# A change to a kernel

A Trainium2 kernel in raw Bass. Each change is traced through the code before it is run; then its result is given, and at the end why.

## The inputs

From the reference program:

~~~python
D_MODEL = 1024
BATCH = 1
SEQ = 512
DEPTH = 2
N_EVEN = (DEPTH + 1) // 2
N_ODD = DEPTH // 2
ALPHA = (2 * DEPTH) ** 0.25
BETA = (8 * DEPTH) ** -0.25
LN_EPS = 1e-5
SC_WIDTH = D_MODEL
SC_KERNEL = 3
SSM_INNER = D_MODEL
SSM_HEADDIM = 64
SSM_HEADS = SSM_INNER // SSM_HEADDIM
SSM_GROUPS = 2
SSM_STATE = 128
SSM_CONV = 4
SSM_CHUNK = 128
SSM_XBC = SSM_INNER + 2 * SSM_GROUPS * SSM_STATE
MIX0_IN = 3 * SC_WIDTH + SSM_INNER + SSM_XBC + SSM_HEADS
MIX0_OUT = SC_WIDTH + SSM_INNER
FOX_HEADS = 16
FOX_HEADDIM = D_MODEL // FOX_HEADS
FOX_WIDTH = FOX_HEADS * FOX_HEADDIM
FOX_IN = 3 * FOX_WIDTH + FOX_HEADS
FOX_BLOCK = 128
D_FF = 2816
FFN_KERNEL = 3
N_MIXERS = 2
N_ATTN_LAYERS = (DEPTH + N_MIXERS - 1) // N_MIXERS
N_GMLP_LAYERS = DEPTH // N_MIXERS
HEAD_DIM = 64
N_HEADS = D_MODEL // HEAD_DIM
N_KV_HEADS = N_HEADS // 4
KV_GROUP = N_HEADS // N_KV_HEADS
Q_WIDTH = N_HEADS * HEAD_DIM
KV_WIDTH = N_KV_HEADS * HEAD_DIM
QKV_WIDTH = Q_WIDTH + 2 * KV_WIDTH
GRID_W = 64
def setup_inputs(seed=0):
    out = dict(first_inputs(seed))
    for name, value in second_inputs(seed + 1).items():
        if name != "x":
            out[name + "_2"] = value
    return out
def setup_inputs(seed=0):
    import zlib
    import numpy as np
    out = dict(_drawn_inputs(seed))
    spreads = {}
    factors = {'ssm_conv_b': 8.0,
     'ssm_d': 3.624,
     'ssm_norm_g': 8.0,
     'ffn_conv_b': 8.0,
     'norm1_g_2': 3.237,
     'attn_q_norm_g_2': 8.0,
     'attn_k_norm_g_2': 8.0,
     'gmlp_b_in_2': 8.0,
     'gmlp_ln_g_2': 5.559,
     'gmlp_ln_b_2': 44.852,
     'gmlp_b_s_2': 5.918}
    for name, (base, spread) in spreads.items():
        noise = np.random.default_rng([zlib.crc32(name.encode()), seed]).standard_normal(out[name].shape)
        drawn = base * np.exp(spread * noise) if base else spread * noise
        out[name] = __import__('jax').numpy.asarray(drawn.astype(out[name].dtype))
    for name, factor in factors.items():
        out[name] = (out[name] * factor).astype(out[name].dtype)
    return out
~~~

## The kernel

This version passes the check below. Parts that the changes do not touch are left out, as marked.

~~~python
from contextlib import ExitStack
import numpy as np
import concourse.bass as bass
from concourse import mybir
F32 = mybir.dt.float32
F32R = mybir.dt.float32r
ALU = mybir.AluOpType
ACT = mybir.ActivationFunctionType
AX = mybir.AxisListType
P = 128
T = 512
NT = T // P
D = 1024
KD = D // P
HALF = 512
UNIT = 1024
RING = 4
# ... lines 18 to 20 left out
HD = 64
# ... lines 22 to 24 left out
GM_GROUPS = 16
# ... lines 26 to 41 left out
UNITS = [("xbc", 12), ("z", 8), ("scp", 16), ("scb", 8), ("out0", 16), ("up0", 44), ("dn0", 22),
         ("fqk", 16), ("fv", 8), ("fo", 8), ("up1", 44), ("dn1", 22), ("qkv", 12), ("o", 8),
         ("mu0", 32), ("md0", 32), ("gv", 24), ("gu", 24), ("go", 24), ("mu1", 32), ("md1", 32)]
U0 = {}
_n = 0
for _name, _k in UNITS:
    U0[_name] = _n
    _n += _k
TOTAL_UNITS = _n
NUNITS = dict(UNITS)
END = {k: U0[k] + NUNITS[k] for k in U0}
JIT = [("out0", 8), ("dn0", 11), ("fo", 4), ("dn1", 11), ("o", 4), ("md0", 16), ("go", 12), ("md1", 16)]
PAIRS = dict(JIT)
A0 = {}
_n = 0
for _name, _k in JIT:
    A0[_name] = _n
    _n += 2 * _k
# ... lines 60 to 63 left out
XT0 = [0]
for _q in range(8):
    XT0.append(XT0[-1] + (12 if _q in PARTED else 16 if _q == 4 else 8))
EV0 = [_n - 8 for _n in XT0]
PART = (slice(0, 256), slice(256, 512))
# ... lines 69 to 74 stand in the diff
TOK_AT, CUMS_AT = (0, 1, 2), 3
R_AT = (4, 9, 14, 19)
CB_AT = (5, 10, 15, 20)
# ... lines 78 to 109 left out
def build_in(ctx, nc, a, out):
# ... lines 111 to 116 left out
    def at(name, shape, offset, dt=F32):
        return nc.alloc_sbuf_tensor_at(name, shape, dt, offset=offset)
# ... lines 119 to 124 left out
    raw = take("raw", [P, RING, UNIT])
    whi = take("whi", [P, RING, UNIT], F32R)
    wlo = take("wlo", [P, RING, UNIT], F32R)
# ... lines 128 to 136 left out
    arena_at = cursor[0]
# ... lines 138 to 172 left out
    wf_raw = arena("wf_raw", [P, KD, 16], 84)
# ... lines 174 to 184 left out
    ssd_sq = arena("ssd_sq", [P, 2, HALF], 32)
    xdt = arena("xdt", [P, D], 40)
    xdd = arena("xdd", [P, D], 44)
# ... lines 188 to 193 stand in the diff
    gate_rows = nc.dram_tensor("gate_rows", (4, D), F32, kind="Internal").ap()
    hid_ff = arena("hid_ff", [P, NFF, T], 0)
    gt = arena("gt", [P, 2, T], 44)
# ... lines 197 to 202 left out
    qk_at = lambda name, kb: at(name, [P, KD, T], arena_at + 1024 * kb, F32R)
    qhi, qlo, khi, klo = qk_at("qhi", 0), qk_at("qlo", 16), qk_at("khi", 32), qk_at("klo", 48)
    vtok = arena("vtok", [P, NT, D], 64)
    cumx = at("cumx", [P, T], arena_at + 1024 * 80, F32R)
    ident_r = scratch("ident_r", [P, P], 16, F32R)
    cmask_r = scratch("cmask_r", [P, P], 17, F32R)
    oT1 = arena("oT1", [P, KD, T], 16)
    rinv_t = scratch("rinv_t", [P, T], 18)
    rdup = at("rdup", [P, NT, P], arena_at + 1024 * 84)
# ... lines 212 to 215 left out
    oT2 = arena("oT2", [P, KD, T], 24)
# ... lines 217 to 238 left out
    wsraw = actmem("wsraw", [P, GM_GROUPS, P], 0)
# ... lines 240 to 245 left out
    w_hi, w_lo = sem("w_hi"), sem("w_lo")
    unit_done = sem("unit_done")
# ... lines 248 to 255 left out
    res_add, gated = sem("res_add"), sem("gated")
# ... lines 257 to 259 left out
    nrm_done, xt_tp, xt_ev, xt_hi, xt_lo = (
        sem("nrm_done"), sem("xt_tp"), sem("xt_ev"), sem("xt_hi"), sem("xt_lo"))
# ... lines 262 to 274 left out
    ada_acc, mod_tp, mod_sum, mod_done = sem("ada_acc"), sem("mod_tp"), sem("mod_sum"), sem("mod_done")
# ... lines 276 to 291 left out
    ws_in, bs_in, ws_tp, ws_ev, rs_mm, rs_ev, gm_mm, gm_k, gm_z, gm_uv = (
        sem(n) for n in ("ws_in", "bs_in", "ws_tp", "ws_ev", "rs_mm", "rs_ev", "gm_mm", "gm_k", "gm_z", "gm_uv"))
# ... lines 294 to 315 left out
    for b, items in enumerate(blocks):
# ... lines 317 to 349 left out
    def wait_raw(eng, start, e, j):
        s = (start + j) % RING
        if isinstance(e, int):
            eng.wait_ge(raw_in[s], 16 * ((start + e) // RING + 1))
        else:
            eng.wait_ge(raw_in[s], (e - j) * 4 + 16 * ((start + j) // RING + 1))
# ... lines 356 to 369 left out
    def sp_load(sp, start, e, j, src, dst):
        u = start + e
        s = (start + j) % RING
        if not isinstance(u, int):
            sp.wait_ge(w_lo, e + (start - RING + 1))
        elif u >= RING:
            sp.wait_ge(w_lo, u - RING + 1)
# ... lines 377 to 400 left out
    def sp_pairs(sp, name, w, c_even, c_odd, n):
        start = U0[name]
        def body(i):
            for j in range(RING):
# ... lines 405 to 407 left out
                sp.wait_ge(w_lo, i * RING + (start + j - RING + 1))
# ... lines 409 to 423 left out
    def _(sp):
# ... lines 425 to 443 left out
        with sp.Fori(0, 6) as h:
            for j in range(4):
                s = (start + j) % RING
                at_col = sp_value(sp, h * HALF + GM_HALF)
                sp.wait_ge(w_lo, h * 4 + (start + j - RING + 1))
# ... lines 449 to 454 left out
        sp.wait_ge(res_add, 60)
        sp.dma_start(y_out[:, :, 0:HALF], xres[:, :, 0:HALF]).then_inc(out_in, 16)
        for t in range(NT):
            sp.wait_ge(res_add, 60 + t + 1)
# ... lines 459 to 461 left out
    def _(pool):
        def lo_part(u, j):
            pool.wait_ge(w_hi, u + 1)
            pool.tensor_tensor(wlo[:, j], raw[:, j], whi[:, j].bitcast(F32), ALU.subtract).then_inc(w_lo, 1)
        def rope_q1():
            n = 0
            def step(ins):
                nonlocal n
                ins.then_inc(q1_step, 1)
                n += 1
            heads8 = lambda x: x.rearrange("p (h d) -> p h d", d=HD)
            pair = lambda x: x.rearrange("p (h d e) -> p h d e", d=HD // 2, e=2)
            for t in range(NT):
                pool.wait_ge(q1_copied, t + 1)
                pool.tensor_tensor(sqb[:, t], q1raw[:, t], q1raw[:, t], ALU.mult).then_inc(q1_sq, 1)
            pool.wait_ge(q_sum, 15)
            for t in range(NT):
                tabs = gcs[:, 0, t, 1].rearrange("p (d e) -> p d e", e=2)
                if t:
                    pool.wait_ge(q1_step, n)
                step(pool.tensor_tensor(heads8(qn[:]), heads8(q1raw[:, t]),
                                        hsum[:, 2, t].unsqueeze(2).to_broadcast([P, 8, HD]), ALU.mult))
                pool.wait_ge(q1_step, n)
                step(pool.tensor_tensor(heads8(ra[:]), heads8(qn[:]),
                                        gcs[:, 0, t, 0].unsqueeze(1).to_broadcast([P, 8, HD]), ALU.mult))
                for e in range(2):
                    step(pool.tensor_tensor(pair(rb[:])[:, :, :, e], pair(qn[:])[:, :, :, 1 - e],
                                            tabs[:, :, e].unsqueeze(1).to_broadcast([P, 8, HD // 2]), ALU.mult))
# ... lines 490 to 511 stand in the diff
            act.wait_ge(unit_done, e + (start - RING + 1))
        elif u >= RING:
            act.wait_ge(unit_done, u - RING + 1)
        act.activation(whi[:, s], raw[:, s], ACT.Copy).then_inc(w_hi, 1)
    AHEAD = 3
    def a_parts(name, m):
        first = 2 * PAIRS[name] - 3
        if name == DEEP and first <= m < first + 2:
            return ahi2[:, m - first], alo2[:, m - first]
# ... lines 521 to 528 left out
    def act_table(act):
        act.wait_ge(consts_in, 32)
        act.wait_ge(tab_tp, 1)
        act.activation(tab[:, 0:4 * P], ps[:, 0, :], ACT.Copy).then_inc(tab_ready, 1)
        act.wait_ge(tab_tp, 2)
        act.activation(tab[:, 4 * P:6 * P], ps[:, 1, 0:2 * P], ACT.Copy).then_inc(tab_ready, 1)
        act.wait_ge(small_in, 16 * 5)
        act.activation(wf_hi_t[:], wf_raw[:], ACT.Copy).then_inc(wf_hi, 1)
# ... lines 537 to 541 left out
    def act_xt_part(act, q, scale, bias, h, cols=PART):
        c = cols[h]
        for k in range(4):
            act.wait_ge(xt_tp, XT0[q] + 4 * h + k + 1)
            act.activation(ps[:, k, c], ps[:, k, c], ACT.Identity, scale=scale(k), bias=bias(k)).then_inc(xt_ev, 1)
    def act_xt(act, q, scale, bias, k0=0):
        n = XT0[q + 1] - 8
        for k in range(k0, KD):
            act.wait_ge(xt_tp, n + k + 1)
            act.activation(ps[:, k % 4], ps[:, k % 4], ACT.Identity, scale=scale(k), bias=bias(k)).then_inc(xt_ev, 1)
    def act_xbc(act):
        S = U0["xbc"]
# ... lines 554 to 574 left out
    def act_narrow(act, q):
        act.wait_ge(narrow_mm, q + 1)
        act.activation(narrow[0:16], ps[0:16, 1], ACT.Copy).then_inc(narrow_ev, 1)
    def act_soft_exp(act, s_dve, s_act):
        act.wait_ge(s_dve, 3)
        act.activation(sm[:, 3], sm[:, 2], ACT.Exp, scale=-1.0).then_inc(s_act, 1)
# ... lines 581 to 583 left out
    def act_fv(act):
        S = U0["fv"]
        for e in range(8):
            act_whi(act, S + AHEAD, e, e % RING)
            if e == 6:
                act.activation(ident_r[:], ident, ACT.Copy).then_inc(mask_ready, 1)
                act.activation(cmask_r[:], cmask, ACT.Copy).then_inc(mask_ready, 1)
    def act_z(act):
        S = U0["z"]
# ... lines 593 to 609 left out
    def act_mix(act):
        S = U0["scp"]
        for v in range(MIX):
            act_whi(act, S + AHEAD, v, v % 4)
            if v < 16 and v % 2:
# ... lines 615 to 618 left out
                act.activation(hb[:, b], ps[:, bank_f(v)], ACT.Copy).then_inc(sc_h, 1)
# ... lines 620 to 623 left out
    def act_ssd_at(act, v):
        if v in TOK_AT:
            for g in range(4 * v, 4 * v + 4, 2):
                t, r = divmod(g, 3)
                act.wait_ge(tok_tp, g + 1)
                if r < 2:
                    act.activation(xs_tok[:, t, r * HALF:(r + 1) * HALF], ps[:, g % 4], ACT.Copy).then_inc(tok_ev_a, 1)
                else:
                    act.activation(b_tok[:, t], ps[:, g % 4, 0:256], ACT.Copy).then_inc(tok_ev_a, 1)
# ... lines 633 to 637 left out
        if v in R_AT:
# ... lines 639 to 647 left out
            for g in range(2):
                m = mbuf[:, 8 * g:8 * g + 8]
                act.wait_ge(ssd_d, 16 * c + 8 * g + 8)
                act.activation(m, m, ACT.Exp, scale=-1.0).then_inc(ssd_e, 1)
# ... lines 652 to 657 left out
    def act_out0_head(act, split, step):
        act.wait_ge(scb_done, 8)
        act.wait_ge(gt_sq, 8)
        act.activation(mv[:], sumsq[:], ACT.Sqrt, scale=1.0 / HALF, bias=eps_ln[:, 0:1]).then_inc(gt_std, 1)
        step(2, 2, 0, 0)
        step(3, 3, 0, 0)
        for k in range(KD):
            act.wait_ge(gt_tp, k + 1)
            act.activation(ya_yb[:, 8 + k], ps[:, 4 + k % 4], ACT.Copy, scale=col("normg", k)).then_inc(gt_ev, 1)
        act.wait_ge(gt_ev, 8)
    def act_first_splits(act, src):
        for m in range(2):
            act.activation(ahi[:, m], src[:, 2 * m:2 * m + 2], ACT.Copy).then_inc(a_hi, 1)
    def act_jit(act, name, src, after_h0=None, last=False, head=None):
        H, S, A = PAIRS[name], U0[name], A0[name]
        def split(m0, e, j, k0):
            k = k0 + e
            x = src[:, 2 * k:2 * k + 2] if isinstance(k, int) else src[:, bass.ds(e * 2 + 2 * k0, 2)]
            act.activation(ahi[:, (m0 + j) % 2], x, ACT.Copy).then_inc(a_hi, 1)
        def step(m0, k0, e, j, whi_too=True):
            if whi_too:
                act_whi(act, S + m0 + 1, e, j)
            act.wait_ge(unit_done, e + (S + m0 - 1))
            split(m0, e, j, k0)
        first = 2
        if head:
            head(act, split, step)
            first = 4
# ... lines 686 to 688 left out
        run(act, H - first, lambda e, j: step(first, first, e, j))
# ... lines 690 to 696 left out
        if name == DEEP:
            def deep_split(m):
                k = m - H
                act.activation(a_parts(name, m)[0], src[:, 2 * k:2 * k + 2], ACT.Copy).then_inc(a_hi, 1)
            deep_split(2 * H - 3)
            deep_split(2 * H - 2)
            act_whi(act, S, 2 * H - 2, 2 * H - 2)
            act_whi(act, S, 2 * H - 1, 2 * H - 1)
# ... lines 705 to 710 stand in the diff
        act.activation(warm[:, n:n + 1], eps_ln[:, 0:1], ACT.Sqrt)
    def load_gb(act, dst, g_ap, b_ap):
        act.dma_start(dst[:, 0], g_ap.to_broadcast([P, D])).then_inc(gb_in, 16)
        act.dma_start(dst[:, 1], b_ap.to_broadcast([P, D])).then_inc(gb_in, 16)
    def act_ln_std(act, r, t):
        act.wait_ge(aggr_done, NT * r + t + 1)
# ... lines 717 to 728 stand in the diff
            act.activation(nrm[:, t, c], xres[:, t, c], ACT.Identity, scale=rstd[:, t:t + 1], bias=rstd2[:, t:t + 1]
                           ).then_inc(nrm_done, 1)
        norm(2, 0)
# ... lines 732 to 736 left out
        act_xt_part(act, r + 1, scale, bias, 1)
        norm(2, 1)
        norm(3, 1)
        act_xt(act, r + 1, scale, bias, 4)
    def act_ffn(act, L):
        S, FA, FD = U0[f"up{L}"], 66 * L, 110 * L
        for lo, hi, ada in FFN_PARTS:
            if lo == 10:
                act_first_splits(act, hid_ff)
# ... lines 746 to 752 stand in the diff
                    if ada:
                        for s in range(2):
                            if lo == 0:
                                act.wait_ge(xt_lo, XT0[2 * L + 2])
                            if lo or b:
                                act.wait_ge(ada_acc, i * 4 + (32 * L + 2 * b + s - 1))
                            act.dma_start(adaraw[s][:], w_ada[L][:, bass.ds(i, 1), 2 * b + s]).then_inc(ada_in[s], 16)
                    act_whi(act, S + AHEAD, i * RING + 2 * b + 1, 2 * b + 1)
                    act.wait_ge(unit_done, i * RING + (S + 2 * b + 2))
                    if lo:
                        act.wait_ge(ff_dve, i * 10 + (FD + 5 * b - 5))
                    act.activation(ut[:, b], ps[:, bank_f(2 * b + 1)], ACT.Identity, scale=col(f"cw{L}_2u", pr),
# ... lines 765 to 767 left out
    def act_fox_qk(act):
        S = U0["fqk"]
        for e in range(16):
            dst, scale = (qhi, HD ** -0.5) if e < 8 else (khi, 1.0)
            act_whi(act, S + AHEAD, e, e % RING)
            act.wait_ge(unit_done, S + e + 1)
            act.activation(dst[:, e % 8], ps[:, bank_f(e)], ACT.Copy, scale=scale).then_inc(fqk_hi, 1)
# ... lines 775 to 780 left out
    def act_attn(act, A, ptb, causal, hook=None, build=None):
        B, G = 64 * A, 32 * A
        def p_out(w):
# ... lines 784 to 790 left out
            act.activation(ptb[:, z, 0:N], ps[:, TBANK, 0:N], ACT.Copy).then_inc(at_pt_a, 1)
# ... lines 792 to 810 left out
            act.activation(nrm[:, t, h * HALF:(h + 1) * HALF], xres[:, t, h * HALF:(h + 1) * HALF], ACT.Square,
                           accum_out=sumsq[:, t, h:h + 1]).then_inc(sq_done, 1)
    def act_rms_std(act, s, t, scale, bias):
# ... lines 814 to 819 stand in the diff
            act.wait_ge(res_add, 8 * r + 4 + t + 1)
            act.wait_ge(sq_done, 8 * s + t)
            act.activation(nrm[:, t, HALF:], xres[:, t, HALF:], ACT.Square, accum_out=sumsq[:, t, 1:2]).then_inc(sq_done, 1)
            act.wait_ge(sq_done, 8 * s + t + 1)
            act_rms_std(act, s, t, 1.0 / D, mv[:, t, 1:2])
        def norm(t, h):
            c = slice(h * HALF, (h + 1) * HALF)
            act.wait_ge(rms_rstd, 4 * s + t + 1)
# ... lines 828 to 841 stand in the diff
        norm(3, 1)
        act_xt(act, r + 1, norm_scale(s), norm_shift(s), 4)
    def act_double_tail(act, r, name):
# ... lines 845 to 851 left out
        def norm(t, h):
            c = slice(h * HALF, (h + 1) * HALF)
            act.wait_ge(rms_rstd, t + 1)
            act.activation(nrm[:, t, c], xres[:, t, c], ACT.Copy, scale=rstd2[:, t:t + 1]).then_inc(nrm_done, 1)
        def parts(i):
            act_xt_part(act, 4, norm_scale(0), norm_shift(0), i, DOUBLE_PART)
# ... lines 858 to 865 left out
        act_next_whi(act, name, 0)
        parts(0)
# ... lines 868 to 881 left out
    def act_qkv(act):
        S = U0["qkv"]
# ... lines 884 to 886 left out
        for e in range(13):
            if e < 12:
                act_whi(act, S + AHEAD, e, e % 4)
            if e in (4, 8):
# ... lines 891 to 897 left out
                if hh == 0:
                    for t in range(NT):
                        act.activation(v2[:, t], ps[:, b0 + t, 256:512], ACT.Copy).then_inc(v_ev, 1)
# ... lines 901 to 903 left out
        for j in range(K_BUILDS):
            act.wait_ge(bd_tp, j + 1)
            act.activation(kT[:, j], ps[:, j], ACT.Copy).then_inc(bd_ev_a, 1)
        act.wait_ge(unit_done, END["qkv"])
        for t in range(NT):
            act.activation(q1raw[:, t], ps[:, 4 + t], ACT.Copy).then_inc(q1_copied, 1)
    def act_q1_std(act):
        act.wait_ge(q_sum, 14)
        act.activation(hsum[:, 1], hsum[:, 0], ACT.Sqrt, scale=1.0 / HD, bias=eps_ln[:, 1:2]).then_inc(q_std, 1)
    def act_build_at(act, g):
        p = g // 4 + 1
        if g % 4 == 0 and Q_FIRST <= p < 8:
            act.wait_ge(bd_tp, K_BUILDS + p + 1)
            act.activation(qT[:, p], ps[:, RBANK], ACT.Copy, scale=HD ** -0.5).then_inc(bd_ev_a, 1)
# ... lines 918 to 920 left out
    def act_mlp(act, L):
        S = U0[f"mu{L}"]
        def unit(e, j):
            act_whi(act, S + AHEAD, e, j)
            act.wait_ge(unit_done, e + (S + 1))
            v = e + (32 * L - 1)
            if not isinstance(v, int) or v > 0:
                act.wait_ge(mlp_done, v)
            act.activation(relu[:, j % 2], ps[:, bank_f(j)], ACT.Relu).then_inc(relu_done, 1)
# ... lines 930 to 937 left out
    def act_gv(act):
        S = U0["gv"]
# ... lines 940 to 949 left out
        for e in range(25):
            if e < 24:
                act_whi(act, S + AHEAD, e, e % 4)
            if e == 2:
                for b in range(4):
                    act.wait_ge(ws_tp, b + 1)
                    act.activation(wsT[:, 4 * b:4 * b + 4], ps[:, b], ACT.Copy).then_inc(ws_ev, 1)
            if e == 3:
                for b in range(4):
                    act.wait_ge(rs_mm, b + 1)
                    act.activation(rs_b[:, 4 * b:4 * b + 4], ps[:, b], ACT.Copy).then_inc(rs_ev, 1)
# ... lines 961 to 970 left out
    def act_gu(act):
        S = U0["gu"]
# ... lines 973 to 989 left out
    def gate_head(s):
        def head(act, split, step):
# ... lines 992 to 1001 left out
            act.wait_ge(unit_done, U0[("o", "md0", "go", "md1")[s]])
# ... lines 1003 to 1005 left out
    def _(act):
# ... lines 1007 to 1011 left out
        act.activation(ccol[:], tab[:, TAB["c"]:TAB["c"] + KD], ACT.Silu).then_inc(prep, 1)
# ... lines 1013 to 1023 left out
        act.activation(wf_hi_t[:], wf_raw[:], ACT.Copy).then_inc(wf_hi, 1)
        act_fox_qk(act)
        act_fv(act)
        def beside_fox(g):
            if g == EARLY:
                act.wait_ge(unit_done, END["fv"])
                for t in range(2):
                    act.activation(vtok[:, t, HALF:], ps[:, 4 + t], ACT.Copy).then_inc(fv_ev_a, 1)
# ... lines 1032 to 1054 left out
        for s, (name, src) in enumerate((("o", oT2), ("md0", hid_mlp), ("go", vg), ("md1", hid_mlp))):
            if name == "md0":
# ... lines 1057 to 1063 left out
            def squares(h, r=r, s=s):
                act_square(act, s + 1, h, lambda t: act.wait_ge(res_add, 8 * r + 4 * h + t + 1))
            if name == "md1":
                act_jit(act, name, src, last=True, head=gate_head(s))
# ... lines 1068 to 1075 stand in the diff
        for k in range(KD):
            dve.wait_ge(xt_tp, k + 1)
            dve.tensor_copy(xhi[:, k], ps[:, k % 4]).then_inc(xt_hi, 1)
            dve.wait_ge(xt_hi, k + 1)
            dve.tensor_tensor(xlo[:, k], ps[:, k % 4], xhi[:, k].bitcast(F32), ALU.subtract).then_inc(xt_lo, 1)
    def dve_xt_part(dve, q, h, cols=PART, ks=range(4)):
        c = cols[h]
        for k in ks:
            dve.wait_ge(xt_ev, EV0[q] + 4 * h + k + 1)
            dve.tensor_copy(xhi[:, k, c], ps[:, k, c]).then_inc(xt_hi, 1)
            dve.wait_ge(xt_hi, XT0[q] + 4 * h + k + 1)
            dve.tensor_tensor(xlo[:, k, c], ps[:, k, c], xhi[:, k, c].bitcast(F32), ALU.subtract).then_inc(xt_lo, 1)
    def dve_xt(dve, q, ks=range(4, KD)):
        n = XT0[q + 1] - XT0[q] - 8
        for k in ks:
            dve.wait_ge(xt_ev, EV0[q] + n + k + 1)
            dve.tensor_copy(xhi[:, k], ps[:, k % 4]).then_inc(xt_hi, 1)
            dve.wait_ge(xt_hi, XT0[q] + n + k + 1)
            dve.tensor_tensor(xlo[:, k], ps[:, k % 4], xhi[:, k].bitcast(F32), ALU.subtract).then_inc(xt_lo, 1)
    def dve_xbc(dve):
        with dve.Fori(0, 3) as i:
# ... lines 1097 to 1148 left out
    def dve_mix(dve):
        S = U0["scp"]
# ... lines 1151 to 1242 left out
    def dve_first_splits(dve, name, src):
        for m in range(2):
            dve.wait_ge(a_hi, A0[name] + m + 1)
            dve.tensor_tensor(alo[:, m], src[:, 2 * m:2 * m + 2], ahi[:, m].bitcast(F32), ALU.subtract).then_inc(a_lo, 1)
    def dve_jit(dve, name, src, after_h0, head=None, head_at=2, done=0):
        H, A = PAIRS[name], A0[name]
        def step(m0, k0, e, j):
# ... lines 1250 to 1252 left out
            dve.tensor_tensor(alo[:, s], x, ahi[:, s].bitcast(F32), ALU.subtract).then_inc(a_lo, 1)
        first = done
        if head:
# ... lines 1256 to 1258 left out
            first = head_at
# ... lines 1260 to 1265 left out
        else:
            run(dve, H - 5, lambda e, j: step(H + 2, 2, e, j))
            for m in range(2 * H - 3, 2 * H):
                hi, lo = a_parts(name, m)
                dve.wait_ge(a_hi, A + m + 1)
                dve.tensor_tensor(lo, src[:, 2 * (m - H):2 * (m - H) + 2], hi.bitcast(F32), ALU.subtract).then_inc(a_lo, 1)
    def wait_tile(eng, r, name, t):
        if t < NT - 1:
            eng.wait_ge(tile_done, 3 * r + t + 1)
        else:
            eng.wait_ge(unit_done, END[name])
    def dve_ln_tile(dve, r, h, t):
        x = xres[:, t, h * HALF:(h + 1) * HALF]
        n = 8 * r + 4 * h + t + 1
        dve.scalar_tensor_tensor(x, x, ALPHA, ps[:, 4 * h + t], ALU.mult, ALU.add).then_inc(res_add, 1)
        dve.wait_ge(res_add, n)
        dve.bn_stats(stats[:, t, h], x).then_inc(stat_done, 1)
    def dve_ln_half0(dve, r, name):
        dve.wait_ge(unit_done, U0[name] + PAIRS[name])
# ... lines 1285 to 1288 left out
    def dve_ln_moments(dve, r, name, t):
        wait_tile(dve, r, name, t)
        dve_ln_tile(dve, r, 1, t)
        dve.wait_ge(stat_done, 8 * r + 4 + t + 1)
        dve.bn_aggr(mv[:, t], stats[:, t, 0:2].rearrange("p a b -> p (a b)")).then_inc(aggr_done, 1)
# ... lines 1294 to 1297 left out
    def dve_ln_tail(dve, r, name):
        def norm(t, h):
            c = slice(h * HALF, (h + 1) * HALF)
            dve.tensor_scalar(nrm[:, t, c], xres[:, t, c], mv[:, t, 0:1], rstd[:, t:t + 1], ALU.subtract, ALU.mult
# ... lines 1302 to 1305 left out
        dve_ln_moments(dve, r, name, 0)
        dve_ln_moments(dve, r, name, 1)
# ... lines 1308 to 1310 left out
        dve_ln_moments(dve, r, name, 2)
        for t in range(2):
            negative(t)
# ... lines 1314 to 1338 stand in the diff
            dve.scalar_tensor_tensor(xres[:, t], xres[:, t], mv[:, t, 0:1], gb3[:, 0], ALU.subtract, ALU.mult
                                     ).then_inc(res_mul, 1)
            dve.wait_ge(res_mul, NT * r + t + 1)
            dve.scalar_tensor_tensor(xres[:, t], xres[:, t], rstd[:, t:t + 1], gb3[:, 1], ALU.mult, ALU.add
                                     ).then_inc(res_done, 1)
        def inverse(t):
            dve.wait_ge(rms_std, t + 1)
            dve.reciprocal(rstd2[:, t:t + 1], std2[:, t:t + 1]).then_inc(rms_rstd, 1)
        dve.wait_ge(gb_in, 32 * (r + 1))
        for t in range(NT):
            if t == 3:
                dve_xt_part(dve, 4, 0, DOUBLE_PART)
                inverse(2)
            dve_ln_moments(dve, r, name, t)
            if 0 < t < 3:
                inverse(t - 1)
            affine(t)
        dve_xt_part(dve, 4, 1, DOUBLE_PART, ks=(0, 1))
        inverse(3)
        dve_xt_part(dve, 4, 1, DOUBLE_PART, ks=(2, 3))
        dve_xt_part(dve, 4, 2, DOUBLE_PART)
    def resid_steps(dve, r):
        def scale(t):
            dve.tensor_tensor(xres[:, t], nrm[:, t], gb[:, 0], ALU.mult).then_inc(res_mul, 1)
# ... lines 1363 to 1369 left out
        for lo, hi, ada in FFN_PARTS:
# ... lines 1371 to 1410 left out
    def dve_fox_lo(dve, e):
        hi, lo, scale = (qhi, qlo, HD ** -0.5) if e < 8 else (khi, klo, 1.0)
# ... lines 1413 to 1429 left out
    def dve_fv(dve, h, tiles):
        dve.wait_ge(unit_done, U0["fv"] + 4 * h + 4)
# ... lines 1432 to 1469 left out
    def dve_gated_tile(dve, s, h, t):
# ... lines 1471 to 1473 left out
        dve.tensor_tensor(xres[:, t, c], part, xres[:, t, c], ALU.add).then_inc(res_add, 1)
    def dve_gated_half0(dve, s, name):
        dve.wait_ge(unit_done, U0[name] + PAIRS[name])
# ... lines 1477 to 1479 left out
    def dve_rms_tail(dve, s, name):
        def inverse(t):
            dve.wait_ge(rms_std, 4 * (s + 1) + t + 1)
            dve.reciprocal(rstd[:, t:t + 1], std2[:, t:t + 1]).then_inc(rms_rstd, 1)
            dve.wait_ge(rms_rstd, 4 * (s + 1) + t + 1)
# ... lines 1485 to 1492 left out
        tile(0)
        tile(1)
        for t in range(2):
# ... lines 1496 to 1506 stand in the diff
        for t in range(NT):
            wait_tile(dve, 4 + s, name, t)
            dve_gated_tile(dve, s, 1, t)
    def dve_qkv(dve):
        n = 0
        dve.wait_ge(qkg_in, 48)
        dve.wait_ge(xt_lo, XT0[5])
# ... lines 1514 to 1568 left out
    def dve_mlp(dve, L):
        def unit(e, j):
            dve.wait_ge(relu_done, e + (32 * L + 1))
            dve.scalar_tensor_tensor(hid_mlp[:, bass.ds(e, 1)], ps[:, bank_f(j):bank_f(j) + 1], 0.0,
                                     relu[:, j % 2:j % 2 + 1], ALU.max, ALU.mult).then_inc(mlp_done, 1)
# ... lines 1574 to 1577 left out
    def dve_gm(dve):
        S = U0["gv"]
# ... lines 1580 to 1595 left out
        for t in range(NT):
            v = vg_part(t, 0, NGM)
            dve.tensor_scalar(v, v, mv[:, t, 0:1], rstd[:, t:t + 1], ALU.subtract, ALU.mult).then_inc(gv_nrm, 1)
# ... lines 1599 to 1627 left out
    def _(dve):
# ... lines 1629 to 1633 left out
        dve.tensor_tensor(wf_lo_t[:], wf_raw[:], wf_hi_t[:].bitcast(F32), ALU.subtract).then_inc(wf_lo, 1)
# ... lines 1635 to 1650 left out
        dve.tensor_tensor(wf_lo_t[:], wf_raw[:], wf_hi_t[:].bitcast(F32), ALU.subtract).then_inc(wf_lo, 1)
        dve_fox_hot(dve)
        scale, shift = resid_steps(dve, 1)
# ... lines 1654 to 1714 left out
        for _ in range(n):
# ... lines 1716 to 1725 left out
    def pe_xt_part(pe, q, h):
        if q == 4:
            tiles, norms = DOUBLE_TILES[h], (2, 3, 6)[h]
        else:
            tiles, norms = (2 * h, 2 * h + 1), (2, 6 if q < 4 else 5)[h]
        if h == 0:
            pe.wait_ge(res_add, 8 * q - 4)
        pe.wait_ge(nrm_done, 8 * (q - 1) + norms)
        for k in range(4):
            if h:
                pe.wait_ge(xt_lo, XT0[q] + 4 * h - 4 + k + 1)
            for t in tiles:
                ins = pe_xt_block(pe, nrm, k, t)
            ins.then_inc(xt_tp, 1)
    def pe_xt_late(pe, q, k):
        pe.wait_ge(nrm_done, 8 * q)
        pe.wait_ge(xt_lo, XT0[q + 1] - 8 + k - 3)
        for t in range(NT):
            ins = pe_xt_block(pe, nrm, k, t)
        ins.then_inc(xt_tp, 1)
    def pe_x_late(pe, k):
        pe.wait_ge(xb_in, 32)
        pe.wait_ge(xt_lo, k - 3)
# ... lines 1749 to 1751 left out
    def pe_table(pe):
        pe.wait_ge(tab_in, TAB_LOADS)
        pe.wait_ge(xt_lo, 6)
# ... lines 1755 to 1758 left out
    def pe_f(pe, name, freed, q=None, after=None):
        S, n = U0[name], NUNITS[name]
        def parts(j):
            slot = (S + j) % RING
            return (w[:, slot].rearrange("p (k n) -> p k n", k=KD) for w in (whi, wlo))
        def unit(e, j):
            pe.wait_ge(w_lo, e + (S + 1))
            wh, wl = parts(j)
            for k in range(KD):
                ins = mm3(pe, ps[:, bank_f(j)], wh[:, k], wl[:, k], xhi[:, k], xlo[:, k], k == 0, k == KD - 1)
            ins.then_inc(unit_done, 1)
        if q == 0:
            for h in range(2):
                for e in range(3):
                    if h == 0:
                        pe.wait_ge(w_lo, e + 1)
                    elif e == 2:
                        pe_table(pe)
                    wh, wl = parts(e)
                    for k in range(4 * h, 4 * h + 4):
                        if e == 0:
                            pe.wait_ge(xt_lo, k + 1)
                        ins = mm3(pe, ps[:, bank_f(e)], wh[:, k], wl[:, k], xhi[:, k], xlo[:, k], k == 0, k == KD - 1)
                    if h:
                        ins.then_inc(unit_done, 1)
                    elif e == 0:
# ... lines 1785 to 1825 stand in the diff
                pe.wait_ge(s, v)
                unit(e, e % RING)
                after(e)
        elif n // RING == 2:
            for e in range(RING, n):
                s, v = freed(1, e % RING)
                pe.wait_ge(s, v)
                unit(e, e % RING)
        else:
            with pe.Fori(1, n // RING) as i:
                for j in range(RING):
                    s, v = freed(i, j)
                    pe.wait_ge(s, v)
                    unit(i * RING + j, j)
    def pe_t_unit(pe, start, e, j, bank0, lh, ll, first, blocks=None, tiles=range(NT), done=True, mid=None):
        slot = (start + j) % RING
        pe.wait_ge(w_lo, e + (start + 1))
        wh = whi[:, slot].rearrange("p (k n) -> p k n", k=2)
        wl = wlo[:, slot].rearrange("p (k n) -> p k n", k=2)
        for k in range(2):
            if mid and k:
                mid()
            if blocks is not None:
                pe.wait_ge(xt_lo, blocks + k + 1)
            for t in tiles:
                out = ps[:, bank0 + t]
                st = first and k == 0
# ... lines 1853 to 1858 left out
    def pe_fv(pe):
        S = U0["fv"]
# ... lines 1861 to 1872 left out
    def pe_t_tail(pe, u0, a_pair, bank0, q):
        for t, i in ((0, 0), (1, 0), (0, 1), (1, 1), (2, 0), (2, 1), (3, 0), (3, 1)):
            u, s = u0 + i, (a_pair + i) % 2
            pe.wait_ge(w_lo, u + 1)
            pe.wait_ge(a_lo, a_pair + i + 1)
            wh = whi[:, u % RING].rearrange("p (k n) -> p k n", k=2)
            wl = wlo[:, u % RING].rearrange("p (k n) -> p k n", k=2)
# ... lines 1880 to 1890 left out
    def pe_t_deep(pe, name, q):
        H, S, A = PAIRS[name], U0[name], A0[name]
        for t in range(NT):
            for m in range(2 * H - 4, 2 * H):
                u = S + m
                pe.wait_ge(w_lo, u + 1)
                pe.wait_ge(a_lo, A + m + 1)
                lh, ll = a_parts(name, m)
                wh = whi[:, u % RING].rearrange("p (k n) -> p k n", k=2)
                wl = wlo[:, u % RING].rearrange("p (k n) -> p k n", k=2)
# ... lines 1901 to 1911 left out
    def pe_t_jit(pe, name, free, mid=None, head=None, q=None):
        H, S, A = PAIRS[name], U0[name], A0[name]
        for h in range(2):
            for s, v in free(h):
                pe.wait_ge(s, v)
            def unit(m0, e, j, first):
                pe.wait_ge(a_lo, e + (A + m0 + 1))
                s = (m0 + j) % 2
                pe_t_unit(pe, S + m0, e, j, 4 * h, ahi[:, s], alo[:, s], first)
# ... lines 1921 to 1946 left out
    def pe_z(pe):
        S = U0["z"]
# ... lines 1949 to 1957 left out
    def pe_mix(pe):
        S = U0["scp"]
        pe.wait_ge(z_done, 4)
        for v in range(MIX):
# ... lines 1962 to 1965 left out
            pe.wait_ge(w_lo, S + v + 1)
            wh, wl = (w[:, (S + v) % RING].rearrange("p (k n) -> p k n", k=KD) for w in (whi, wlo))
# ... lines 1968 to 2130 left out
    def pe_qkv(pe):
        S = U0["qkv"]
# ... lines 2133 to 2184 left out
    def pe_gm(pe):
        S, SU = U0["gv"], U0["gu"]
        def unit(e0, j, b, **kw):
            pe_t_unit(pe, S, e0 + j, j, 4 * b, xhi[:, 2 * j:2 * j + 2], xlo[:, 2 * j:2 * j + 2], j == 0, **kw)
# ... lines 2189 to 2199 left out
        unit(0, 0, 1, blocks=XT0[6], tiles=(0, 1), done=False)
        unit(0, 1, 1, blocks=XT0[6] + 2, tiles=(0, 1), done=False, mid=lambda: pe_xt_part(pe, 6, 1))
        pe.wait_ge(res_add, 48)
        unit(0, 0, 1, blocks=XT0[6] + 4, tiles=(2, 3))
        for k in range(4, KD):
            pe_xt_late(pe, 6, k)
        unit(0, 1, 1, blocks=XT0[6] + 6, tiles=(2, 3))
# ... lines 2207 to 2229 left out
        for e in range(NGM):
# ... lines 2231 to 2235 left out
            wh, wl = (w[:, (SU + e) % RING].rearrange("p (k n) -> p k n", k=KD) for w in (whi, wlo))
# ... lines 2237 to 2242 left out
    def _(pe):
# ... lines 2244 to 2254 left out
        pe_f(pe, "fqk", lambda i, j: (fqk_lo, i * 4 + (j - 3)), q=2,
             after=lambda e: pe_forget(pe, e))
# ... lines 2257 to 2286 left out
~~~

## The check

Each version is built for the chip and then run in the instruction-level simulator with its race detector on. The run must end, and the outputs must be finite and agree with the reference within bounds. A version can fail by a data race, a semaphore race, a deadlock, NaN or inf, wrong values, a read of memory that it has not written, or a refusal by the build. The simulator fills memory that was never written with NaN and refuses most reads of bytes that still belong to an earlier tile. The race detector takes semaphore waits and drains, with what follows from them, as order. Queue order serves between TensorE's matmuls and transposes, except in the row-tile case below; on another engine it does not order a compute instruction's write after an earlier compute instruction's read, whatever the distance. It also counts as data races, when nothing orders them, two engines on one PSUM bank and 32-partition quadrant, reads included; two matmuls from different row tiles of one tiling mode into one bank and quadrant; and two Pool instructions in which different Q7 cores both read or both write the same 16 partitions, the cores being counted from each operand's start partition. A wait on an engine's compute instruction covers its earlier compute instructions. Most reads of SBUF or PSUM bytes last written under another tensor's name are refused, padding included.

## Change 1, to the kernel above

~~~diff
--- before.py
+++ after.py
@@ -69,6 +69,9 @@
 DOUBLE_TILES = ((0, 1), (2,), (3,))
 DOUBLE_PART = (slice(0, 256), slice(256, 384), slice(384, 512))
 DEEP = "dn1"
+SPOT_KB = {"up0": (32, 36, 40, 20), "fqk": (48, 52, 56, 60), "up1": (32, 36, 40, 12), "mu0": (48, 52, 56, 60),
+           "mu1": (48, 52, 56, 60)}
+SPOTTED = [U0[_name] + _k for _name in SPOT_KB for _k in (2, 3)]
 KEEP_START = (14, 24)
 SMALL_AFTER, FORGET_AFTER, CUM_AFTER = 3, 8, 11
 MIX = 24
@@ -188,6 +191,11 @@
     y_off = arena("y_off", [P, D], 76)
     prev = arena("prev", [P, D], 80)
     cbm = arena("cbm", [P, 2, P], 84)
+    spot_hi, spot_lo = {}, {}
+    for name, kbs in SPOT_KB.items():
+        for k in range(2):
+            spot_hi[U0[name] + 2 + k] = at(f"whi_{name}_{k}", [P, UNIT], arena_at + 1024 * kbs[2 * k], F32R)
+            spot_lo[U0[name] + 2 + k] = at(f"wlo_{name}_{k}", [P, UNIT], arena_at + 1024 * kbs[2 * k + 1], F32R)
     nrm = arena("nrm", [P, NT, D], 64)
     gb = actmem("gb", [P, 2, D], 0)
     gate = scratch("gate", [P, D], 8)
@@ -490,22 +498,33 @@
                 pool.wait_ge(q1_step, n)
                 step(pool.tensor_tensor(qr[:, t, 8:16], heads8(ra[:]), heads8(rb[:]), ALU.add))
             assert n == Q1_STEPS
-        turn = END["qkv"] // RING
+        def lo_spot(u):
+            pool.wait_ge(w_hi, u + 1)
+            pool.tensor_tensor(spot_lo[u][:], raw[:, u % RING], spot_hi[u][:].bitcast(F32), ALU.subtract).then_inc(w_lo, 1)
+        def turns(first, end):
+            with pool.Fori(first, end) as i:
+                for j in range(RING):
+                    lo_part(i * RING + j, j)
+        rope_turn = END["qkv"] // RING
         assert END["qkv"] % RING == 0
-        with pool.Fori(0, turn) as i:
+        done = 0
+        for turn in sorted({u // RING for u in SPOTTED} | {rope_turn}):
+            if turn > done:
+                turns(done, turn)
             for j in range(RING):
-                lo_part(i * RING + j, j)
-        for j in range(RING - 1):
-            lo_part(END["qkv"] + j, j)
-        rope_q1()
-        lo_part(END["qkv"] + RING - 1, RING - 1)
-        with pool.Fori(turn + 1, TOTAL_UNITS // RING) as i:
-            for j in range(RING):
-                lo_part(i * RING + j, j)
+                u = turn * RING + j
+                if turn == rope_turn and j == RING - 1:
+                    rope_q1()
+                if u in SPOTTED:
+                    lo_spot(u)
+                else:
+                    lo_part(u, j)
+            done = turn + 1
+        turns(done, TOTAL_UNITS // RING)
     LAST = TOTAL_UNITS
     def act_whi(act, start, e, j):
         u, s = start + e, (start + j) % RING
-        if isinstance(u, int) and u >= LAST:
+        if isinstance(u, int) and (u >= LAST or u in SPOTTED):
             return
         wait_raw(act, start, e, j)
         if not isinstance(u, int):
@@ -705,6 +724,9 @@
             deep_split(2 * H - 1)
         if last:
             step(2 * H - 1, H - 1, 0, 0, whi_too=False)
+    def act_spot_whi(act, u):
+        wait_raw(act, u, 0, 0)
+        act.activation(spot_hi[u][:], raw[:, u % RING], ACT.Copy).then_inc(w_hi, 1)
     def act_next_whi(act, name, k):
         act_whi(act, END[name] + k, 0, 0)
     def act_sqrt_table(act, n):
@@ -717,12 +739,13 @@
         act.activation(std[:, t:t + 1], mv[:, t, 1:2], ACT.Sqrt, bias=eps_ln[:, 0:1]).then_inc(std_done, 1)
     def act_ln_tail(act, r, name, g_ap, b_ap, scale, bias):
         act_next_whi(act, name, 1)
+        act_spot_whi(act, END[name] + 2)
         act_sqrt_table(act, r)
         act_ln_std(act, r, 0)
         act_ln_std(act, r, 1)
+        act_spot_whi(act, END[name] + 3)
         act_xt_part(act, r + 1, scale, bias, 0)
         act_ln_std(act, r, 2)
-        act_next_whi(act, name, 2)
         def norm(t, h):
             c = slice(h * HALF, (h + 1) * HALF)
             act.wait_ge(neg_mean, NT * r + t + 1)
@@ -746,7 +769,8 @@
             with act.Fori(lo, hi) as i:
                 for b in range(2):
                     pr = i * 2 + b
-                    act_whi(act, S + AHEAD, i * RING + 2 * b, 2 * b)
+                    if lo or b:
+                        act_whi(act, S + AHEAD, i * RING + 2 * b, 2 * b)
                     act.wait_ge(unit_done, i * RING + (S + 2 * b + 1))
                     act.activation(gt[:, b], ps[:, bank_f(2 * b)], ACT.Identity, scale=col(f"cw{L}_2g", pr),
                                    bias=col(f"cb{L}g", pr)).then_inc(ff_act, 1)
@@ -814,6 +838,8 @@
         act.activation(std2[:, t:t + 1], sumsq[:, t, 1:2], ACT.Sqrt, scale=scale, bias=bias).then_inc(rms_std, 1)
     def act_rms_tail(act, s, r, name, early):
         act_next_whi(act, name, 1)
+        if early:
+            act_spot_whi(act, END[name] + 2)
         act_sqrt_table(act, 3 + s)
         act.wait_ge(half_sq, s)
         def square(t):
@@ -828,14 +854,16 @@
             act.activation(nrm[:, t, c], xres[:, t, c], ACT.Copy, scale=rstd[:, t:t + 1]).then_inc(nrm_done, 1)
         square(0)
         square(1)
+        if early:
+            act_spot_whi(act, END[name] + 3)
         act_xt_part(act, r + 1, norm_scale(s), norm_shift(s), 0)
-        if early:
-            act_next_whi(act, name, 2)
         square(2)
         norm(0, 1)
         norm(2, 0)
         square(3)
         norm(3, 0)
+        if name == "md0":
+            act.dma_start(wsraw[:], a["gmlp_w_s_2"][0].rearrange("g p q -> p g q")).then_inc(ws_in, 16)
         act_xt_part(act, r + 1, norm_scale(s), norm_shift(s), 1)
         norm(1, 1)
         norm(2, 1)
@@ -1068,8 +1096,6 @@
             else:
                 act_jit(act, name, src, after_h0=lambda: squares(0), head=gate_head(s))
                 act_rms_tail(act, s + 1, r, name, early=name != "md0")
-                if name == "md0":
-                    act.dma_start(wsraw[:], a["gmlp_w_s_2"][0].rearrange("g p q -> p g q")).then_inc(ws_in, 16)
                 if name == "md0":
                     act_next_whi(act, name, 2)
     def dve_x_first(dve):
@@ -1314,25 +1340,19 @@
         dve_xt_part(dve, r + 1, 0, ks=(0, 1))
         dve_ln_inverse(dve, r, 2)
         negative(2)
+        dve_ln_moments(dve, r, name, 3)
         dve_xt_part(dve, r + 1, 0, ks=(2,))
-        dve_ln_moments(dve, r, name, 3)
-        dve_xt_part(dve, r + 1, 0, ks=(3,))
         dve_ln_inverse(dve, r, 3)
         negative(3)
+        dve_xt_part(dve, r + 1, 0, ks=(3,))
         dve_xt_part(dve, r + 1, 1)
-        dve_xt(dve, r + 1, ks=(4, 5))
+        dve_xt(dve, r + 1)
         scale, shift = resid_steps(dve, r)
         dve.wait_ge(gb_in, 32 * (r + 1))
         dve.wait_ge(nrm_done, 8 * r + 8)
-        if r == 1:
-            dve_xt(dve, r + 1, ks=(6, 7))
-            return
-        scale(0)
-        dve_xt(dve, r + 1, ks=(6,))
-        scale(1)
-        dve_xt(dve, r + 1, ks=(7,))
-        scale(2)
-        scale(3)
+        if r != 1:
+            for t in range(NT):
+                scale(t)
     def dve_double_tail(dve, r, name):
         def affine(t):
             dve_ln_inverse(dve, r, t)
@@ -1496,11 +1516,12 @@
             inverse(t)
             norm(t, 0)
         tile(2)
-        dve_xt_part(dve, 5 + s, 0, ks=(0, 1, 2))
+        dve_xt_part(dve, 5 + s, 0, ks=(0, 1))
         inverse(2)
         tile(3)
+        dve_xt_part(dve, 5 + s, 0, ks=(2,))
+        inverse(3)
         dve_xt_part(dve, 5 + s, 0, ks=(3,))
-        inverse(3)
         dve_xt_part(dve, 5 + s, 1)
         dve_xt(dve, 5 + s)
     def dve_last_tail(dve, s, name):
@@ -1785,41 +1806,49 @@
                         for k in range(4, KD):
                             pe_x_late(pe, k)
         elif q is not None:
+            first = [tuple(x[:, (S + e) % RING] for x in (whi, wlo)) if e < 2 else (spot_hi[S + e], spot_lo[S + e])
+                     for e in range(RING)]
             def product(e, k, c, stop=False):
-                wh, wl = parts(e)
+                wh, wl = (x.rearrange("p (k n) -> p k n", k=KD) for x in first[e])
                 out, rh, rl = ps[:, bank_f(e), c], xhi[:, k, c], xlo[:, k, c]
                 pe.matmul(out, wh[:, k], rh, start=k == 0 and c is PART[0], stop=False, skip_group_check=True)
                 pe.matmul(out, wh[:, k], rl, start=False, stop=False, skip_group_check=True)
                 return pe.matmul(out, wl[:, k], rh, start=False, stop=stop, skip_group_check=True)
-            for h in range(2):
-                for k in range(4):
-                    pe.wait_ge(xt_lo, XT0[q] + 4 * h + k + 1)
-                    for e in range(2):
-                        if not h and k == 0:
-                            pe.wait_ge(w_lo, S + e + 1)
-                            pe.wait_ge(res_add, 8 * q - 3 + e)
-                        product(e, k, PART[h])
-                if h:
-                    for k in range(4, KD):
-                        pe_xt_late(pe, q, k)
-                for k in range(4):
-                    if not h and k == 0:
-                        pe.wait_ge(w_lo, S + 3)
-                        pe.wait_ge(res_add, 8 * q - 1)
-                    if not h and k == 2:
-                        pe_xt_part(pe, q, 1)
-                    product(2, k, PART[h])
+            for k in range(2):
+                pe.wait_ge(xt_lo, XT0[q] + k + 1)
+                for e in range(3):
+                    if k == 0:
+                        pe.wait_ge(w_lo, S + e + 1)
+                        pe.wait_ge(res_add, 8 * q - 3 + e)
+                    product(e, k, PART[0])
+            pe.wait_ge(w_lo, S + RING)
+            pe.wait_ge(res_add, 8 * q)
+            for k in range(2):
+                product(3, k, PART[0])
+            for k in range(2, 4):
+                pe.wait_ge(xt_lo, XT0[q] + k + 1)
+                for e in range(RING):
+                    product(e, k, PART[0])
+                if k == 2:
+                    pe_xt_part(pe, q, 1)
+            for k in range(4):
+                pe.wait_ge(xt_lo, XT0[q] + 4 + k + 1)
+                for e in range(RING):
+                    product(e, k, PART[1])
+                if k >= 2:
+                    pe_xt_late(pe, q, 2 * k)
+                    pe_xt_late(pe, q, 2 * k + 1)
             for k in range(4, KD):
                 pe.wait_ge(xt_lo, XT0[q] + 4 + k + 1)
-                for e in range(3):
+                for e in range(RING):
                     ins = product(e, k, slice(0, T), k == KD - 1)
                     if k == KD - 1:
                         ins.then_inc(unit_done, 1)
-            pe.wait_ge(res_add, 8 * q)
-        for e in range(0 if q is None else 3, RING):
-            unit(e, e)
-            if after:
-                after(e)
+        if q is None or q == 0:
+            for e in range(0 if q is None else 3, RING):
+                unit(e, e)
+        if after:
+            after(RING - 1)
         if after:
             for e in range(RING, n):
                 s, v = freed(e // RING, e % RING)
~~~

### Trace

1. Hunks in order.
 - `SPOT_KB`, `SPOTTED`: new unit list and arena addresses.
 - `spot_hi`/`spot_lo`: ten pairs of [P, 1024] F32R tensors, 4 KiB each, over the arena.
 - Pool: `lo_spot`, `turns`, loop over special turns; semaphores `w_hi`, `w_lo`.
 - `act_whi`: early return for spotted units.
 - `act_spot_whi`: new Act writer.
 - `act_ln_tail`, `act_rms_tail`: spots replace `act_next_whi(.., 2)`; the `wsraw` DMA moves earlier.
 - `act_ffn`: first `act_whi` guarded by `if lo or b`.
 - DVE LN and RMS tails: order of xt parts, moments and inverses; scales after `dve_xt`.
 - `pe_f`: first four units become products into banks `bank_f(0..3)`; `after(RING - 1)`.

2. Unit numbers. up0 starts at 60, fqk 126, up1 158, mu0 244, mu1 380. `SPOTTED` is 62, 63, 128, 129, 160, 161, 246, 247, 382, 383. Tails: END of out0, dn0, fo, o and go is 60, 126, 158, 244, 380, so `END[name] + 2` and `+ 3` are always keys. md0 has `early` false and END 308, not a key. dn1 uses the double tail.

3. Does Pool keep unit order? The special turns are 15, 32, 40, 59, 61, 95. `turns(0, 15)` gives units 0..59; turn 15 gives 60, 61 by `lo_part`, 62, 63 by `lo_spot`; `turns(16, 32)` follows. Turn 32 is 128, 129 spotted, then 130, 131. Turn 59 runs 236..238, then `rope_q1()`, then 239, as before. Turn 60 is one Fori trip. The end is `turns(96, 111)`, with 444 / 4 = 111. Every unit increments `w_lo` once in order.

4. Does Act count `w_hi` in order? In the tail: END+1, END+2, END+3. Next is fqk e=0, start 129, in `SPOTTED`, so it returns; e=1 is unit 130. For up0 the guard `if lo or b` must act only at i=0. The same loop has `if lo or b: act.wait_ge(ada_acc, i * 4 + ...)` and `if lo: act.wait_ge(ff_dve, ...)`, guards that fit a first part holding one trip. `FFN_PARTS` itself is left out. With one trip, b=0 is skipped (unit 63 done) and the next is S+4 = 64.
 In `act_mlp`, e must be an int at e=0 for the return to work. The guard `not isinstance(v, int) or v > 0` shows that ints do occur, and at L=0, e=0 v is -1; the calling lines are left out.

5. Raw ring. `wait_raw(act, 62, 0, 0)` asks `raw_in[2] >= 16 * 16`. The load of 62 needs `w_lo >= 59`, of 63 `w_lo >= 60`; those splits need only `unit_done >= 56`. No wait on the tail's own products, so no cycle. Pool's subtraction is in time for the reload of raw: unit 66 loads after `w_lo >= 63`.

6. Slots left empty. Unit 66 enters whi slot 2 after `unit_done >= 63`. The last reader of slot 2 was unit 58. Unit 64 in slot 0 waits `unit_done >= 61`, which arrives only after the last product of unit 60. That closes it.

7. Arena bytes of the spots. up0 uses 32, 36, 40, 20; hid_ff covers 0..44 at 2 KiB per row, so these are rows 16..21 and 10, 11. DVE writes row 10 after later units' `unit_done`, hence after units 62, 63. up1's 12 KiB is row 6, also later. mu0/mu1 48..64 are `hid_mlp` rows 24..31 if it begins at 0 (the line is left out), written after `relu_done`, which follows `unit_done`. fqk's 48..64 is `klo`, filled from e=8.
 Earlier owners: at fo the source fits oT1 at 16..32; khi at 32..48 and qhi at 0..16 are dead. For dn0 hid_ff ends at 44. For out0, could 20 KiB hold ya_yb data still being split? The spot for 63 comes after `act_ln_std(act, r, 1)`, which waits `aggr_done` 2; DVE reaches that after its splits, and Pool's write follows Act's `w_hi`. The first spot at 32/36 precedes this, guarded by `unit_done >= END-2`; ssd_sq ends before the out0 head proceeds (`gt_sq` 8). The owner of 36 KiB and the owners of 48..56 at o and go are left out.

8. PE start, q=1, XT0[1]=8. k=0 waits `xt_lo` 9, then `w_lo` 61, `res_add` 5; 62 and 6; 63 and 7. k=1 waits `xt_lo` 10. Then `w_lo` 64, `res_add` 8. half-1 tile t sits in bank 4+t, and `res_add` 5+t marks its evacuation; bank 7 waits 8. So no engine pair shares a bank, given `bank_f(e)` = 4+e.
 Flags: start only at k=0 with PART[0]. It clears the whole bank's bits; PART[1] columns then overwrite at their first product, which is k=0 of the second half, and accumulate after. The full-width k=4..7 adds to both. Each of e=0..3 gets 8 k values on both halves, and e=3 increments `unit_done` last.

9. Transposes. `pe_xt_part(pe, 1, 1)` after k=2 waits `xt_lo` 9, 10, 11, 12 before banks 0..3. It needs `nrm_done` 6. `pe_xt_late` 4, 5 wait `xt_lo` 13, 14, already below 15 held at that point; 6, 7 wait 15, 16 with 16 held. Banks 0..3 are therefore free of DVE reads. xhi rows 4..7 are read only after `xt_lo` 17..20.

10. Cycle check, LN. DVE: part 0 k=0, 1; inverse 2; negative 2; moments 3 (`unit_done` END, from the PE tail); k=2; inverse 3; negative 3; k=3; part 1; late. Act: part 0, std 2, norm(2,0) on negative 2, later norms, part 1. PE blocks on `res_add` 8 from moments 3, which does not need the new products. Part 1 needs k=3, which DVE reaches once Act gives std 3; Act is then not waiting on PE. Late rows need `nrm_done` 8, from norms after Act's part 1, whose transposes are already issued. No loop.

11. RMS. DVE: k=0, 1, inverse 2, tile 3, k=2, inverse 3, k=3. Act square(2), norm(0,1), norm(2,0) on inverse 2, square(3) on tile 3, norm(3,0) on inverse 3. Each needs only an earlier DVE item. md0 uses the same order; `pe_gm` waits on `xt_lo` alone, so it is only delayed.

12. Scales. They follow `nrm_done` 8r+8, so Act no longer reads xres; r=1 still leaves them outside. The `wsraw` DMA now follows norm(3,0), which waits `rms_rstd` for tile 3, so gated tiles and PE's md0 work are past. gb's last scaling is many stages older; other tenants of actmem 0..8 are left out.

13. `after`. Formerly a q=2 call ran after(3) once; now the same. A caller with q None and `after` would lose 0..2; the visible caller is fqk only.

14. Operand forms: fp32 raw minus bitcast spot, same as `lo_part`. The products call `x.rearrange` on the handle `spot_hi[S+e]` without `[:]`, where other tensors are indexed first. The language permits `tensor.rearrange`, so this probably builds, but it is the one untested form.

15. Weighing: no printed line yields a race or cycle. The riskiest access is Pool's write of unit 63's lo part at 20 KiB, closed by `act_ln_std(act, r, 1)` before the spot. What remains is unseen arena tenants and `act_mlp`'s loop form. The forecast is a pass.

Verdict before the run: it passes the check (chance of passing: 75 in 100).

### Result

The version passed the check. It also gave the right result on a Trainium2 chip.

## Why change 1 passed

A near version failed with a data race:

~~~text
RaceCondition: Single-core race (core 0)
WRITE(acc_126) without proper synchronization with prior op READ(wlo_up0_1_102) which is PE instruction #1942, but this WRITE is only synchronized with PE instructions through #1936.
Prior Instruction I-11488 :  PE Matmult out=[dt.float32@ps_set+3584:[[4096, 128], [1, 512]]] in=[dt.float32r@xhi_52_set+3584:[[4096, 128], [1, 512]], dt.float32r@wlo_up0_1_102_set+896:[[1024, 128], [1, 128]]] start_tensor_calc=False stop_tensor_calc=True tile_size=(128, 128) tile_position=(0, 0)  update:S[unit_done]++1
[cut]
~~~

From that version to this one:

~~~diff
--- before.py
+++ after.py
@@ -70,5 +70,5 @@
 DOUBLE_PART = (slice(0, 256), slice(256, 384), slice(384, 512))
 DEEP = "dn1"
-SPOT_KB = {"up0": (32, 36, 40, 60), "fqk": (48, 52, 56, 60), "up1": (32, 36, 40, 60), "mu0": (48, 52, 56, 60),
+SPOT_KB = {"up0": (32, 36, 40, 20), "fqk": (48, 52, 56, 60), "up1": (32, 36, 40, 12), "mu0": (48, 52, 56, 60),
            "mu1": (48, 52, 56, 60)}
 SPOTTED = [U0[_name] + _k for _name in SPOT_KB for _k in (2, 3)]
~~~

The easiest place to break is where unit 63's low part sits while PE still reads it. The near version put `up0`'s last entry at 60. Its message shows `acc_126` written while PE #1942 reads `wlo_up0_1_102`, with order only through #1936.

That matmul has output offset 3584 = 7 × 512 (bank 7), `wlo` offset 896 = 7 × 128, and `unit_done` ++. It is the last product of `for e in range(RING)` at k = 7. With three matmuls per product, #1936 likely ends e = 1, so the FFN scratch write follows unit 61, not 63. The line placing `acc` is left out, but the message shows that it shares bytes with `wlo_up0_1`, which that version put at 60..64 KiB.

`"up0": (32, 36, 40, 20)` moves the block to rows 10 and 11 of `hid_ff`. Row 10 belongs to pair 10 (i = 5, b = 0), whose gate copy waits `unit_done` 5·4 + 60 + 1 = 81, past the 64 that ends unit 63. For `up1`, 12 KiB is row 6 (i = 3), waiting 12 + 158 + 1 = 171, past 162.

The rule, from the message and the check: a byte reused by another engine needs a semaphore wait covering its last reader. `fqk`, `mu0` and `mu1` keep 60, and the run passed.

The trace in hindsight. The forecast was right. Step 7 decided it: "DVE writes row 10 after later units' `unit_done`" recounts to 81 against 64. It did not name the FFN scratch beyond 44 KiB, where the near version failed, and step 15 credits only the earlier-owner side, `act_ln_std(act, r, 1)`.

Step 11 is false: "`pe_gm` waits on `xt_lo` alone". The printed code also has `pe.wait_ge(res_add, 48)`; DVE's tile 3 now comes earlier, so no harm follows.

Steps 4, 7, 8 and 12 rested on left-out lines: `FFN_PARTS` and the `act_mlp` calls, the owners at 36 and 48..56 KiB, `bank_f`, other `actmem` tenants. The pass settles these for the simulator, and step 14's `x.rearrange` on a bare handle built. The chip run gave the right result.

To carry over. When an operand buffer is placed over an arena that the next phase reuses, compare the semaphore value behind the first overlapping write with the one that ends the buffer's last read. Do this especially when interleaving several units delays that last read.
